# A change to a kernel

A Trainium2 kernel in raw Bass. Each change is traced through the code before it is run; then its result is given, and at the end why.

## The inputs

From the reference program:

~~~python
D_MODEL = 1024
BATCH = 1
SEQ = 512
DEPTH = 2
HEAD_DIM = 64
FOURIER_WIDTH = D_MODEL // 4
FOURIER_CH = HEAD_DIM
N_FOURIER_GROUPS = FOURIER_WIDTH // FOURIER_CH
ATTN_WIDTH = D_MODEL // 2
N_Q_HEADS = ATTN_WIDTH // HEAD_DIM
N_KV_HEADS = 2
KV_WIDTH = N_KV_HEADS * HEAD_DIM
MEM_WIDTH = D_MODEL // 4
N_MEM_HEADS = MEM_WIDTH // HEAD_DIM
N_MEM = 256
MIX_WIDTH = FOURIER_WIDTH + ATTN_WIDTH + MEM_WIDTH
IN_WIDTH = FOURIER_WIDTH + ATTN_WIDTH + 2 * KV_WIDTH + MEM_WIDTH
WINDOW = 128
BLOCK = 128
ROPE_THETA = 10000.0
D_FF = -(-8 * D_MODEL // (3 * 256)) * 256
EPS = 1e-6
NEG_INF = -1e30
D_FF_2 = 2816
NORM_EPS = 1e-6
LRU_WIDTH = 512
LRU_HEADS = 8
LRU_HEAD_DIM = LRU_WIDTH // LRU_HEADS
LRU_CONV_WIDTH = 4
LRU_C = 8.0
MLA_HEADS = 8
QK_NOPE_DIM = 64
QK_ROPE_DIM = 32
V_HEAD_DIM = 64
Q_LORA_RANK = 384
KV_LORA_RANK = 256
Q_BLOCK = 128
CONV_CH = 512
CONV_WIDTH = 31
N_BRANCH = 3
IN_A = 2 * LRU_WIDTH
IN_B = Q_LORA_RANK + KV_LORA_RANK + QK_ROPE_DIM
def setup_inputs(seed=0):
    out = dict(first_inputs(seed))
    for name, value in second_inputs(seed + 1).items():
        if name != "x":
            out[name + "_2"] = value
    return out
def setup_inputs(seed=0):
    import zlib
    import numpy as np
    out = dict(_drawn_inputs(seed))
    spreads = {}
    factors = {'sink': 8.0,
     'ffn1_norm_2': 8.0,
     'mix_norm_2': 4.463,
     'lru_conv_b_2': 2.886,
     'lru_b_gate_2': 25.369,
     'q_norm_2': 8.0,
     'kv_norm_2': 8.0,
     'conv_dw_b_2': 20.977,
     'conv_ln_g_2': 64.0,
     'conv_ln_b_2': 64.0,
     'conv_b_out_2': 47.665,
     'ffn2_norm_2': 8.0,
     'final_norm_2': 21.48,
     'b_in_2': 2.826}
    for name, (base, spread) in spreads.items():
        noise = np.random.default_rng([zlib.crc32(name.encode()), seed]).standard_normal(out[name].shape)
        drawn = base * np.exp(spread * noise) if base else spread * noise
        out[name] = __import__('jax').numpy.asarray(drawn.astype(out[name].dtype))
    for name, factor in factors.items():
        out[name] = (out[name] * factor).astype(out[name].dtype)
    return out
~~~

## The kernel

This version passes the check below. Parts that the changes do not touch are left out, as marked.

~~~python
from contextlib import ExitStack
import numpy as np
import concourse.bass as bass
from concourse import mybir
F32 = mybir.dt.float32
F32R = mybir.dt.float32r
I32 = mybir.dt.int32
ALU = mybir.AluOpType
ACT = mybir.ActivationFunctionType
P = 128
DEPTH = 2
SEQ = 512
# ... lines 13 to 52 left out
    at, columns = 0, {}
# ... lines 54 to 58 left out
    at = -(-at // P) * P
# ... lines 60 to 74 left out
            m[base + j + half, r] = -1.0
        else:
            m[base + j - half, r] = 1.0
    return m
CONSTS = {}
def constants():
    parts = []
    def add(name, a):
        wide = np.zeros((P, a.shape[1]), np.float32)
        wide[:a.shape[0]] = a
        CONSTS[name] = (sum(p.shape[1] for p in parts), a.shape[1])
        parts.append(wide)
    i = np.arange(P)
    add("ident", np.eye(P, dtype=np.float32))
    causal = np.where(i[None, :] <= i[:, None], 0.0, MASKED)
    add("causal", np.concatenate([np.zeros((P, 3 * P)), causal], axis=1))
    add("rot_pe", rotate_half(P, PE_DIM // 2))
    add("freq", rope_frequencies())
    before = np.where(i[None, :] >= i[:, None], 0.0, MASKED)
    add("window", np.concatenate([before, np.zeros((P, P)), causal], axis=1))
    rot = rotate_half(P, HEAD // 2)
    add("rot_q", rot)
    for j in range(2):
        dup = np.zeros((P, P), np.float32)
        dup[HEAD * j + i % HEAD, i] = 1.0
        add(f"dup{j}", dup)
        add(f"rot_k{j}", dup @ rot)
    n = np.arange(HEAD)
    ang = 2 * np.pi * ((n[:, None] * n[None, :]) % HEAD) / HEAD
    for name, m in (("dft_cos", np.cos(ang) / 8.0), ("dft_sin", -np.sin(ang) / 8.0)):
        add(name, np.kron(np.eye(2), m).astype(np.float32))
    return np.ascontiguousarray(np.concatenate(parts, axis=1).astype(np.float32))
def sequence_dft():
    n = np.arange(SEQ // 2)
    k = np.concatenate([np.arange(0, SEQ, 2), np.arange(1, SEQ, 2)])
    ang = 2 * np.pi * ((n[:, None] * k[None, :]) % SEQ) / SEQ
    return np.ascontiguousarray(
        (np.stack([np.cos(ang), np.sin(ang)], axis=1) / np.sqrt(SEQ)).astype(np.float32))
class Tally:
    wrong = []
    carrier = None
    def __init__(self, eng_name):
        self.eng_name = eng_name
        self.n, self.turn, self.per_turn = {}, None, {}
        self.unit = self.split = self.group = 0
    def apart(self, eng):
        if self.turn is not None:
            eng.sem_inc(self.carrier, 1)
    def one(self, name, by=1):
        self.n[name] = self.n.get(name, 0) + by
        return by
    def now(self, name):
        value = self.n.get(name, 0)
        if self.turn is not None and self.per_turn.get(name, 0):
            value = self.turn * self.per_turn[name] + value
        return value
    def next(self, name, by=1):
        self.one(name, by)
        return self.now(name)
    def turns(self, eng, first, end, per_turn, label):
        start = dict(self.n)
        eng.sem_inc(self.carrier, 1)
        with eng.Fori(first, end) as turn:
            self.per_turn = per_turn
            self.turn = turn
            for name, n in per_turn.items():
                self.n[name] = self.n.get(name, 0) - first * n
            shifted = dict(self.n)
            yield turn
            for name in set(self.n):
                made = self.n[name] - shifted.get(name, 0)
                if name in per_turn and made == 0:
                    self.n[name] = start.get(name, 0)
                    continue
                if made != per_turn.get(name, 0):
                    self.wrong.append((label, name, made, self.eng_name))
                self.n[name] = start.get(name, 0) + (end - first) * made
            self.turn = None
GROUPS = ((2, 3, 4, 5), (0, 1), (6, 7))
RANKS = ((3, 4), (0, 1, 2))
# ... lines 155 to 161 stand in the diff
COPY_AT = {key: n + 1 for n, key in enumerate(key for key in SEVEN_ORDER if key[1] not in ("P4", "P2"))}
LAST_USE = ("P1", "P1", "P7", "P7", "P6", "P6", "P4", "P4", "P2", "P5", "P3")
MIX_UNITS = (((2, 3, 4, 5), (0, 1, 6, 7)), ((2, 3, 4, 5), (0, 1, 6, 7)))
FF_FOURS = tuple(tuple(range(k, k + 4)) for k in range(0, FC - 2, 4))
FF_UNITS = (FF_FOURS + ((FC - 2, FC - 1),), ((FC - 2, FC - 1),) + FF_FOURS)
PER_TURN = {
    "ffn_in": {"lo_ready": 2, "raw_loaded0": 32, "raw_loaded1": 32},
    "ffn_out": {"hi_ready": 6, "lo_ready": 6, "piece_done": 6, "raw_loaded0": 96, "raw_loaded1": 96,
        "read_out0": 1, "read_out1": 1, "sq_ready": 4, "sq_used": 4},
    "w_out": {"hi_ready": 2, "lo_ready": 2, "piece_done": 2, "raw_loaded0": 32, "raw_loaded1": 32,
        "read_out0": 1, "read_out1": 1},
}
def two_blocks(nc, t, out):
    columns, n_param_tiles = param_columns()
    base = -(-nc.sbuf_base // 64) * 64
    top = [base]
    def place(name, shape, dt=F32, at=None):
        size = 4 * int(np.prod(shape[1:]))
        offset = top[0] if at is None else at
        if at is None:
            top[0] += -(-size // 32) * 32
        return nc.alloc_sbuf_tensor_at(name, shape, dt, offset=offset)
    KB = 1024
    ident = place("ident", [P, P])
    ones = place("ones", [P, P])
    rot_pe = place("rot_pe", [P, P])
    causal = place("causal", [P, SEQ])
    params = place("params", [P, n_param_tiles * P])
    freq = place("freq", [P, 2])
    stats = place("stats", [P, 4, 32])
    sinks = place("sinks", [P, DEPTH * WINDOW_HEADS])
    minus_sinks = place("minus_sinks", [P, DEPTH * WINDOW_HEADS])
    decay = place("decay", [P, 2, DEPTH * LC])
    tiny = place("tiny", [P, 6, DEPTH * LC])
    mean_sq = place("mean_sq", [P, len(GROUPS) * TC])
    minus_half = place("minus_half", [P, len(GROUPS) * TC])
    top[0] = -(-top[0] // LINE) * LINE
    rs = place("rs", [P, SEQ])
    BROADCASTS = top[0]
    rs_b = place("rs_b", [P, SEQ])
    final_gain = place("final_gain", [P, D], at=top[0])
    cosT = place("cosT", [P, SEQ])
    sinT = place("sinT", [P, SEQ])
    X = place("X", [P, 4, SEQ])
    xT = place("xT", [P, DC, SEQ])
    raw = place("raw", [P, 2, UNIT])
    W_HI = top[0]
    w_hi = place("w_hi", [P, 2, UNIT], F32R)
    W_LO = top[0]
    w_lo = place("w_lo", [P, 2, UNIT], F32R)
    w_sums = place("w_sums", [P, 2, UNIT], at=W_LO)
    ROWS_4 = 10 * P
    mla_prob = [place(f"mla_prob{i}", [P, ROWS_4], at=at)
                for i, at in enumerate((W_LO + 4 * UNIT, W_HI + 4 * UNIT, BROADCASTS, BROADCASTS + 4 * ROWS_4))]
    REGION_A = top[0]
    a_hi = place("a_hi", [P, DC, SEQ], F32R)
    a_lo = place("a_lo", [P, DC, SEQ], F32R)
    dft = place("dft", [P, TC // 2, 2, SEQ], at=REGION_A)
    ab = place("ab", [P, TC, SEQ], at=REGION_A + 16 * KB)
    rows = place("rows", [P, n_param_tiles, P], at=REGION_A)
    out_tok = place("out_tok", [P, TC, D], at=REGION_A)
    top[0] += LINE
    REGION_B = top[0]
    h_hi = place("h_hi", [P, FC, SEQ], F32R)
    top[0] += LINE
    H_LO = top[0]
    h_lo = place("h_lo", [P, FC, SEQ], F32R)
    x_tok = place("x_tok", [P, TC, D], at=REGION_B)
    y_tok = place("y_tok", [P, TC, D], at=REGION_B)
    HALF = SEQ // 2
    QUAD = 4 * P
    seven_x = place("seven_x", [P, 11, 4 * HALF], F32R, at=REGION_B + ODD)
    late_hi = place("late_hi", [P, 3, 4 * HALF], F32R, at=REGION_A + 20 * KB + ODD)
    more_hi = place("more_hi", [P, 5, QUAD], F32R, at=REGION_A)
    more_lo = place("more_lo", [P, 5, QUAD], F32R, at=REGION_A + 10 * KB)
    early_hi = place("early_hi", [P, 3, QUAD], F32R, at=H_LO + 32 * KB)
    early_lo = place("early_lo", [P, 3, QUAD], F32R, at=H_LO + 38 * KB)
    more_sums = place("more_sums", [P, 5, QUAD], at=REGION_A + 10 * KB)
    early_sums = place("early_sums", [P, 3, QUAD], at=H_LO + 38 * KB)
    x_sums = place("x_sums", [P, 11, 4 * HALF], at=REGION_B + ODD)
# ... lines 242 to 257 left out
        at = {"S1": 2 * slot, "S4": 2 * slot + 1, "A22": 4}[name]
# ... lines 259 to 263 left out
        at = ("S1", "S4").index(name)
# ... lines 265 to 283 left out
        at = b1[0]
        b1[0] += 4 * int(np.prod(shape[1:]))
        assert b1[0] <= top[0]
        return place(name, shape, dt, at=at)
# ... lines 288 to 354 left out
        for pair in range(MEM_HEADS // 2):
# ... lines 356 to 367 left out
    with stack:
        G = [stack.enter_context(nc.psum_tensor(f"products{i}", [P, 2, SEQ], F32)) for i in range(2)]
# ... lines 370 to 395 left out
        dve_step, act_step, pool_step = sem("dve_step"), sem("act_step"), sem("pool_step")
# ... lines 397 to 401 left out
        sums_ready, form_hi, form_lo = sem("sums_ready"), sem("form_hi"), sem("form_lo")
        c11_ready, c21_ready, c22_ready = sem("c11_ready"), sem("c21_ready"), sem("c22_ready")
# ... lines 404 to 463 left out
        SEVEN_TOTALS = {"seven_done": N_PRODUCTS, "part_copied": len(COPY_AT), "sums_ready": 2 * N_SEVEN,
                        "form_hi": 4 * N_SEVEN, "form_lo": 3 * N_SEVEN, "c11_ready": N_SEVEN, "c21_ready": N_SEVEN,
                        "c22_ready": N_SEVEN, "silu_ready": N_PAIRS, "h_ready": N_PAIRS}
# ... lines 467 to 471 left out
        def z_bank(pair):
            return G[pair][:, 0, 0:HALF]
        def y_bank(pair):
            return G[pair][:, 1, 0:HALF]
# ... lines 476 to 481 left out
        def up_tiles(v):
            return h_full[:, 2 * (N_PLAIN + v // 2):2 * (N_PLAIN + v // 2) + 2, :]
        def out_quarter(v, b, half):
            return (up_tiles(v) if v % 2 else gate_tiles(v))[:, b, half * HALF:(half + 1) * HALF]
        def p7_tile(v):
            return rs_b[:, v % 2 * HALF:(v % 2 + 1) * HALF]
# ... lines 488 to 590 left out
        def _(pe):
# ... lines 592 to 713 left out
            def seven():
# ... lines 715 to 717 left out
                for v, name in SEVEN_ORDER:
                    slot, pair = (first_unit + v) % 2, (first_group + v) % 2
                    if name == "P1":
                        w, x, out, starts = "A11", "B11", z_bank(pair), True
# ... lines 722 to 724 left out
                        else:
                            pe.wait_ge(part_copied, at["part_copied"] + COPY_AT[v - 2, "P3"])
                    elif name == "P7":
                        w, x, out, starts = "S3", "T3", y_bank(pair), True
# ... lines 729 to 731 left out
                    elif name == "P6":
                        w, x, out, starts = "S2", "T2", z_bank(pair), False
                        pe.wait_ge(part_copied, at["part_copied"] + COPY_AT[v, "P1"])
                    elif name == "P4":
                        w, x, out, starts = "A22", "T4", y_bank(pair), False
                        pe.wait_ge(part_copied, at["part_copied"] + COPY_AT[v, "P7"])
                        pe.wait_ge(lo_ready, c.next("lo_ready"))
                        c.unit += 1
                    elif name == "P2":
# ... lines 741 to 743 left out
                    elif name == "P5":
                        w, x, out, starts = "S1", "T1", z_bank(pair), False
                        pe.wait_ge(form_lo, at["form_lo"] + 3 * v + 3)
                        pe.wait_ge(part_copied, at["part_copied"] + COPY_AT[v, "P6"])
                    else:
                        w, x, out, starts = "S4", "B22", z_bank(pair), False
                        pe.wait_ge(part_copied, at["part_copied"] + COPY_AT[v, "P5"])
                    if v == 0:
                        pe.wait_ge(half_lo, halves + ("P1", "P7", "P6", "P4", "P2", "P5", "P3").index(name) + 1)
                    (wh, wl), (xh, xl) = w_form(w, v, slot), X_FORMS[x]
                    for k in range(4):
                        cut, part = slice(k * P, (k + 1) * P), slice(k * HALF, (k + 1) * HALF)
                        for q, (ww, xx) in enumerate(((wh, xh), (wh, xl), (wl, xh))):
                            mm = pe.matmul(out, ww[:, cut], xx[:, part], start=starts and k == 0 and q == 0,
                                           stop=name in ("P2", "P3", "P4") and k == 3 and q == 2, skip_group_check=True)
                    mm.then_inc(seven_done, 1)
                pe.wait_ge(part_copied, at["part_copied"] + COPY_AT[N_SEVEN - 2, "P3"])
                pe.wait_ge(c21_ready, at["c21_ready"] + N_SEVEN)
# ... lines 762 to 776 left out
            def ffn(post_norm, early=False, last_stage=False):
                full(fresh=True)
                full(hooks=sums_beside(early, ((0, 6), (1, 3))))
                for _ in range(2 * N_PLAIN - 2):
# ... lines 781 to 1089 left out
            for l in range(DEPTH):
# ... lines 1091 to 1127 left out
                def heads_piece(blocks, copied=False):
                    pair = c.group % 2
                    free = c.next(f"read_out{pair}")
                    if not copied:
# ... lines 1132 to 1160 left out
                for u in range(2):
# ... lines 1162 to 1165 left out
                    heads_piece([[(head_columns(k, QK, slice(0, 4), slice(HEAD, QK)), both(k)) for k in range(3)]],
                                copied=u == 1)
# ... lines 1168 to 1229 left out
        def _(act):
# ... lines 1231 to 1275 left out
                    act.activation(entry_squares[:, i, :], xT[:, i, :], ACT.Square).then_inc(sq_ready, 1)
                    c.one("sq_used")
            def squares_of_x():
                for i in range(DC):
                    if i >= 3:
                        act.wait_ge(sq_used, c.now("sq_used") - 2)
                    act.activation(X[:, (0, 2, 3)[i % 3], :], xT[:, i, :], ACT.Square).then_inc(sq_ready, 1)
                    c.one("sq_used")
            def high_and_square(chunks, gain):
                group_read()
                c.apart(act)
                for i in chunks if gain else ():
                    c.apart(act)
                    act.activation(a_hi[:, i, :], xT[:, i, :], ACT.Copy, scale=col(*gain, i)).then_inc(ah_ready, 1)
                for i in chunks:
                    if i >= 3:
                        act.wait_ge(sq_used, c.now("sq_used") - 2)
                    act.activation(X[:, (0, 2, 3)[i % 3], :], xT[:, i, :], ACT.Square).then_inc(sq_ready, 1)
                    c.one("sq_used")
            def seven():
                at = {name: c.now(name) for name in SEVEN_TOTALS}
                def begin_sums():
                    act.wait_ge(quarters_ready, c.next("quarters_ready"))
                    act.activation(x_sum("T1"), x_sum("B11"), ACT.Copy, scale=-1.0).then_inc(negated, 1)
                    act.activation(x_sum("T3"), x_sum("B12"), ACT.Copy, scale=-1.0).then_inc(negated, 1)
                    c.one("quarters_ready")
                def half_high(name):
                    act.activation(X_FORMS[name][0], x_sum(name), ACT.Copy).then_inc(half_hi, 1)
                def high_aa(v):
                    s = c.split % 2
                    c.split += 1
                    act.wait_ge(raw_loaded[s], c.next(f"raw_loaded{s}", 32))
                    if v >= 2:
                        act.wait_ge(seven_done, at["seven_done"] + SEVEN_AT[v - 2, "P2"])
                    whole = raw[:, s, :].rearrange("p (k b n) -> p k b n", b=2, n=P)[:, :, 0, :]
                    act.activation(quads_of(w_forms("AA", v, s)[0]), whole, ACT.Copy).then_inc(form_hi, 1)
                def high_sums(name, v, n):
                    act.wait_ge(sums_ready, at["sums_ready"] + 2 * v + n)
                    s = (c.split - 1) % 2
                    act.activation(w_forms(name, v, s)[0], w_pair_sum(name, v, s), ACT.Copy).then_inc(form_hi, 1)
                def high_a22(v):
                    s = (c.split - 1) % 2
                    if v >= 2:
                        act.wait_ge(seven_done, at["seven_done"] + SEVEN_AT[v - 1, "P4"])
                    act.activation(quads_of(w_form("A22", v, s)[0]), quarter(s, A22), ACT.Copy).then_inc(form_hi, 1)
                def copied(v, name, dst, src):
                    act.wait_ge(seven_done, at["seven_done"] + SEVEN_AT[v, name])
                    act.activation(dst, src, ACT.Copy).then_inc(part_copied, 1)
                def high_of_h(p):
                    act.wait_ge(h_ready, at["h_ready"] + p + 1)
                    act.wait_ge(seven_done, at["seven_done"] + SEVEN_AT[N_SEVEN - 1, LAST_USE[p]])
                    act.activation(h_hi[:, 2 * p:2 * p + 2, :], h_full[:, 2 * p:2 * p + 2, :], ACT.Copy).then_inc(hh_ready, 1)
                for i in range(N_PLAIN):
                    if i == 0:
                        unit_done()
                    else:
                        act.wait_ge(piece_done, c.next("piece_done"))
                        high_aa(0)
                        high_sums("SS", 0, 1)
                    group_read()
                    act.activation(X[:, 0:2, :], X[:, 0:2, :], ACT.Silu).then_inc(silu_ready, 1)
                    if i == 0:
                        unit_done()
                        begin_sums()
                        half_high("B11")
                        act.wait_ge(t3_landed, c.next("t3_landed", 16))
                        half_high("T3")
                        act.wait_ge(t1_landed, c.next("t1_landed", 16))
                        act.wait_ge(later_sums, c.next("later_sums"))
                        half_high("T2")
                        act.wait_ge(later_sums, c.next("later_sums"))
                        half_high("T4")
                    else:
                        high_sums("S1S4", 0, 2)
                        high_a22(0)
                    group_skipped()
                first = c.group
                for v in range(N_SEVEN + 2):
                    pair = (first + v) % 2
                    last = v == N_SEVEN - 1
# ... lines 1356 to 1362 stand in the diff
                    elif last:
                        act.wait_ge(seven_done, at["seven_done"] + SEVEN_AT[v - 1, "P2"])
                        split_hi()
                    if v < N_SEVEN:
                        if v and v % 2 == 0:
                            act.wait_ge(h_ready, at["h_ready"] + max(N_PLAIN, v // 2))
                        copied(v, "P1", out_quarter(v, 0, 0), z_bank(pair))
                    if v == 0:
                        act.wait_ge(piece_done, c.next("piece_done"))
                        half_high("B21")
                        half_high("T1")
                        copied(v, "P7", p7_tile(v), y_bank(pair))
# ... lines 1375 to 1385 stand in the diff
                        if v % 2:
                            for ready in (c11_ready, c21_ready, c22_ready):
                                act.wait_ge(ready, at[ready.name] + v)
                            act.wait_ge(part_copied, at["part_copied"] + COPY_AT[v - 1, "P3"])
                            act.activation(gate_tiles(v - 1), gate_tiles(v - 1), ACT.Silu).then_inc(silu_ready, 1)
                    if 0 < v < N_SEVEN:
# ... lines 1392 to 1397 stand in the diff
                        high_a22(v + 1)
                    if v == N_SEVEN:
                        high_of_h(3)
                        act.wait_ge(seven_done, at["seven_done"] + SEVEN_AT[N_SEVEN - 1, "P2"])
                        split_hi()
                for p in range(4, FC // 2):
                    high_of_h(p)
                for name in SEVEN_TOTALS:
                    c.one(name, SEVEN_TOTALS[name])
            def ffn(gain, l, post_norm, between=None, early=False, next_gain=None, squares=True, last=False):
                if not early:
                    operand_and_squares(gain, l)
                seven()
                if post_norm:
                    by_tokens(FF_UNITS)
                    return
                if last:
                    last_tokens()
                    return
                if between:
                    between[0]()
                for i in range(2) if next_gain else c.turns(act, 0, 2, PER_TURN["ffn_out"], "ffn_out"):
                    for j in range(2):
                        for u in range(3):
                            unit_done()
                            if between and i == j == 0:
                                between[1 + u]()
                        if next_gain:
                            high_and_square((4 * i + 2 * j, 4 * i + 2 * j + 1), next_gain)
                        else:
                            group_skipped()
            def by_tokens(halves):
                for half, (banks, units) in enumerate(zip(token_banks(c.group % 2), halves)):
                    for _ in units[1:]:
                        unit_done()
                    if not half:
                        act.wait_ge(tok_done, c.now("tok_done") + TC)
                        split_hi()
                    for t in range(TC):
                        act.wait_ge(tok_done, c.next("tok_done"))
                        act.activation(X[:, t, :], banks[t], ACT.Square,
                                       accum_out=stats[:, 0, half * TC + t:half * TC + t + 1]).then_inc(
                                           stat_ready, c.one("stat_ready"))
                    act.wait_ge(stat_ready, c.now("stat_ready"))
            def last_tokens():
                act.dma_start(final_gain[:], t["final_norm_2"].partition_broadcast(P)).then_inc(gain_loaded, 16)
                for half, units in enumerate(FF_UNITS):
                    for u in range(len(units) - 1):
                        act.wait_ge(piece_done, c.next("piece_done"))
                        if not half or u < len(units) - 2:
                            split_hi()
                        for m in {1: range(4), 3: range(4, 2 * TC)}.get(u, ()) if not half else ():
                            act.wait_ge(turned, n_param_tiles + DC + 1 + m)
                            act.activation(out_tok[:, m // 2, m % 2 * SEQ:(m % 2 + 1) * SEQ], (B4, B5, B6, B7)[m % 4][:],
                                           ACT.Copy).then_inc(tok_copied, 1)
                    if not half:
                        act.wait_ge(tok_done, c.now("tok_done") + TC)
                        split_hi()
                    for i in range(TC):
                        act.wait_ge(x_added, c.next("x_added"))
                        act.activation(X[:, i, :], out_tok[:, i, half * SEQ:(half + 1) * SEQ], ACT.Square,
                                       accum_out=stats[:, 0, half * TC + i:half * TC + i + 1]).then_inc(
                                           stat_ready, c.one("stat_ready"))
                    if not half:
                        act.wait_ge(stat_ready, c.now("stat_ready"))
            def latent_attention(leave):
                def exponentials(i, rows):
                    for r in rows if i < MLA_HEADS else ():
                        if r == row_order[0]:
                            act.wait_ge(m_ready, c.next("m_ready"))
                        tile, at = prob_of[i][:, mla_row(r)], 4 * i + r
                        e = act.activation(tile, tile, ACT.Exp, bias=stats[:, 3, at:at + 1], scale=QK ** -0.5,
                                           accum_out=stats[:, 1, at:at + 1])
                        if r == row_order[-1]:
                            e.then_inc(e_ready, 1)
                def turned(half, n):
                    act.wait_ge(t_ready, c.next("t_ready"))
                    act.activation(mla_turned[half][:, 0:n], mla_turn_bank(2 * pair + half)[:, 0:n], ACT.Copy).then_inc(pt_ready, 1)
                exponentials(0, row_order)
                exponentials(1, row_order)
# ... lines 1478 to 1621 left out
            for l in range(DEPTH):
# ... lines 1623 to 1710 left out
                def whole_piece(dst, blocks, done=None):
# ... lines 1712 to 1714 left out
                    copied = act.activation(dst, G[p][:, 0:blocks, :], ACT.Copy)
                    copied.then_inc(done or read_out[p], 1)
# ... lines 1717 to 1782 left out
        def _(dve):
# ... lines 1784 to 1959 left out
            def seven(gain, l):
# ... lines 1961 to 1977 left out
                def first_sums(v):
                    s = (c.split - 1) % 2
                    if v >= 2:
                        dve.wait_ge(seven_done, at["seven_done"] + SEVEN_AT[v - 2, "P6"])
                    s3, s2 = (quads_of(w_sum(name, v, s)) for name in ("S3", "S2"))
                    stepped(dve.tensor_tensor(s3, quarter(s, A11), quarter(s, A21), ALU.subtract))
                    settled()
                    dve.tensor_tensor(s2, quarter(s, A22), s3, ALU.subtract).then_inc(sums_ready, 1)
                def sum_s4(v):
                    s = (c.split - 1) % 2
                    if v >= 2:
                        dve.wait_ge(seven_done, at["seven_done"] + SEVEN_AT[v - 2, "P3"])
                    s2, s4 = (quads_of(w_sum(name, v, s)) for name in ("S2", "S4"))
                    dve.wait_ge(sums_ready, at["sums_ready"] + 2 * v + 1)
                    stepped(dve.tensor_tensor(s4, quarter(s, A12), s2, ALU.subtract))
# ... lines 1993 to 1996 left out
                def other_sums(v):
                    sum_s4(v)
                    sum_s1(v)
                def low_aa(v):
# ... lines 2001 to 2004 left out
                    if v >= 2:
                        dve.wait_ge(seven_done, at["seven_done"] + SEVEN_AT[v - 2, "P2"])
# ... lines 2007 to 2011 left out
                    if both:
                        dve.wait_ge(sums_ready, at["sums_ready"] + 2 * v + 2)
                    settled()
                    dve.tensor_tensor(lo, w_pair_sum(name, v, s), hi.bitcast(F32), ALU.subtract).then_inc(form_lo, 1)
                def low_a22(v, n=4):
                    s = (c.split - 1) % 2
                    hi, lo = w_form("A22", v, s)
                    dve.wait_ge(form_hi, at["form_hi"] + 4 * v + n)
                    if v >= 2:
                        dve.wait_ge(seven_done, at["seven_done"] + SEVEN_AT[v - 1, "P4"])
                    dve.tensor_tensor(quads_of(lo), quarter(s, A22), quads_of(hi).bitcast(F32), ALU.subtract).then_inc(lo_ready, 1)
                def with_p7(v):
                    dve.wait_ge(part_copied, at["part_copied"] + COPY_AT[v, "P5"])
                    out = out_quarter(v, 1, 1)
                    dve.tensor_tensor(out, out, p7_tile(v), ALU.add).then_inc(c22_ready, 1)
                def with_p4(v, pair):
                    dve.wait_ge(part_copied, at["part_copied"] + COPY_AT[v, "P6"])
                    dve.wait_ge(seven_done, at["seven_done"] + SEVEN_AT[v, "P4"])
                    out = out_quarter(v, 1, 0)
                    dve.tensor_tensor(out, out, y_bank(pair), ALU.add).then_inc(c21_ready, 1)
                def with_p2(v, pair):
                    dve.wait_ge(seven_done, at["seven_done"] + SEVEN_AT[v, "P2"])
                    out = out_quarter(v, 0, 0)
                    dve.tensor_tensor(out, out, w_bank(pair), ALU.add).then_inc(c11_ready, 1)
                def gated(v):
                    dve.wait_ge(silu_ready, at["silu_ready"] + N_PLAIN + v // 2 + 1)
                    dve.wait_ge(part_copied, at["part_copied"] + COPY_AT[v, "P3"])
                    for ready in (c11_ready, c21_ready, c22_ready):
                        dve.wait_ge(ready, at[ready.name] + v + 1)
                    dve.tensor_tensor(up_tiles(v), up_tiles(v), gate_tiles(v), ALU.mult).then_inc(h_ready, 1)
                def low_of_h(p):
                    dve.wait_ge(hh_ready, c.next("hh_ready"))
                    two = slice(2 * p, 2 * p + 2)
                    dve.tensor_tensor(h_lo[:, two, :], h_full[:, two, :], h_hi[:, two, :].bitcast(F32),
                                      ALU.subtract).then_inc(hl_ready, c.one("hl_ready"))
                def plain_gated(i, p):
                    dve.wait_ge(silu_ready, at["silu_ready"] + i + 1)
                    dve.wait_ge(read_out[p], c.now(f"read_out{p}"))
                    dve.tensor_tensor(h_full[:, 2 * i:2 * i + 2, :], X[:, 2:4, :], X[:, 0:2, :], ALU.mult).then_inc(h_ready, 1)
                for i in range(N_PLAIN):
                    if i:
                        dve.wait_ge(later_sums, c.now("later_sums"))
                        for name in ("T2", "T4"):
                            half_low(name)
                    if i:
                        piece()
                        next_weights()
                        first_sums(0)
                        low_aa(0)
                    scaled(X[:, 0:2, :], group(), rs)
                    if i == 0:
                        halves(0, (1, 6))
                        halves(4, (8, 10))
                        c.one("quarters_ready", 2)
                    else:
                        other_sums(0)
                        low_sums("SS", 0, 2)
                        low_sums("S1S4", 0, 3)
                        low_a22(0)
                    piece()
                    p = group()
                    scaled(X[:, 2:4, :], p, rs)
                    if i < N_PLAIN - 1:
                        plain_gated(i, p)
                    if i == 0:
                        split_lo()
                        dve.wait_ge(quarters_ready, c.now("quarters_ready"))
                        half_low("B11")
                        dve.wait_ge(t1_landed, c.next("t1_landed", 16))
                        dve.tensor_tensor(x_sum("T2"), x_sum("B22"), x_sum("T1"), ALU.subtract).then_inc(
                            later_sums, c.one("later_sums"))
                        dve.wait_ge(later_sums, c.now("later_sums"))
                        dve.tensor_tensor(x_sum("T4"), x_sum("B21"), x_sum("T2"), ALU.subtract).then_inc(
                            later_sums, c.one("later_sums"))
                        half_low("T3")
                half_low("B21")
                half_low("T1")
                first, plain_pair = c.group, p
                for v in range(N_SEVEN):
                    pair = (first + v) % 2
# ... lines 2092 to 2102 stand in the diff
                        low_sums("S1S4", 1, 4)
                        with_p2(0, pair)
                        continue
                    if last:
                        split_lo()
                    else:
                        next_weights()
                        first_sums(v + 1)
# ... lines 2111 to 2123 stand in the diff
                    if not last:
                        low_sums("S1S4", v + 1, 3)
                        low_a22(v + 1)
                    else:
                        low_of_h(1)
                        low_of_h(2)
                    with_p2(v, pair)
                with_p7(N_SEVEN - 1)
                gated(N_SEVEN - 1)
                low_of_h(3)
                split_lo()
                for p in range(4, FC // 2):
                    low_of_h(p)
                for name in SEVEN_TOTALS:
                    c.one(name, SEVEN_TOTALS[name])
            def ffn(gain, l, post, scale, between=None, early=False, next_gain=None, squares=True, last=False):
                if not early:
                    sum_entry_squares()
                inverse_rms(rs, D, meanwhile=third_unit)
                seven(gain, l)
                dve.wait_ge(h_ready, c.now("h_ready"))
                if post:
                    by_tokens(FF_UNITS, post, l, next_gain)
                    return
                if last:
                    last_tokens(scale)
                    return
                if not between:
                    begin_sum()
                for i in range(2):
                    for j in range(2):
                        for u in range(3):
                            piece()
                            split_lo()
                            if between and i == j == 0:
                                between[u]()
                                if u == 2:
                                    begin_sum()
                            if u == 0 and i + j:
                                low_and_square((4 * i + 2 * j - 2, 4 * i + 2 * j - 1), next_gain)
                        p = group()
                        x2 = xT[:, bass.ds(i * 4 + 2 * j, 2), :]
                        taken(dve.scalar_tensor_tensor(x2, G[p][:], scale, x2, ALU.mult, ALU.add), p)
                for p in range(2):
                    dve.wait_ge(read_out[p], c.now(f"read_out{p}"))
                low_and_square((DC - 2, DC - 1), next_gain)
            def latent_attention(leave, beside, first_other, rest_of_other):
                def maxima(i, rows):
                    four = slice(4 * i, 4 * i + 4)
                    for r in rows if i < MLA_HEADS else ():
                        n = (r + 1) * P
                        dve.wait_ge(s_ready, c.next("s_ready"))
                        c.apart(dve)
                        dve.tensor_tensor_reduce(
                            prob_of[i][:, mla_row(r)], score_banks[r][:, 0:n], causal[:, SEQ - n:SEQ],
                            1.0, -3.0e38, ALU.add, ALU.max,
                            stats[:, 0, 4 * i + r:4 * i + r + 1]).then_inc(row_read, c.one("row_read"))
                        if r == row_order[-1]:
                            dve.wait_ge(row_read, c.now("row_read"))
                            dve.tensor_scalar(stats[:, 3, four], stats[:, 0, four], -QK ** -0.5, None,
                                              ALU.mult).then_inc(m_ready, 1)
                def scale(h):
                    if h < MLA_HEADS:
                        four = slice(4 * h, 4 * h + 4)
                        dve.wait_ge(e_ready, c.next("e_ready"))
                        c.apart(dve)
                        stepped(dve.reciprocal(stats[:, 2, four], stats[:, 1, four]))
                        settled()
                        for r in row_order:
                            tile = prob_of[h][:, mla_row(r)]
                            scaled_row = dve.tensor_scalar(tile, tile, stats[:, 2, 4 * h + r:4 * h + r + 1], None, ALU.mult)
                        scaled_row.then_inc(p_ready, c.one("p_ready"))
                maxima(0, row_order)
                first_other()
                maxima(1, row_order)
                scale(0)
                maxima(2, row_order)
                scale(1)
                rest_of_other()
                for pair in range(MLA_HEADS // 2):
# ... lines 2204 to 2898 left out
~~~

## The check

Each version is built for the chip and then run in the instruction-level simulator with its race detector on. The run must end, and the outputs must be finite and agree with the reference within bounds. A version can fail by a data race, a semaphore race, a deadlock, NaN or inf, wrong values, a read of memory that it has not written, or a refusal by the build. The simulator fills memory that was never written with NaN and refuses most reads of bytes that still belong to an earlier tile.

## Change 1, to the kernel above

~~~diff
--- before.py
+++ after.py
@@ -155,7 +155,7 @@
 N_PLAIN = 2
 N_SEVEN = 2 * (FC // 2 - N_PLAIN)
 SEVEN_ORDER = [(v - (name == "P3"), name) for v in range(N_SEVEN + 1)
-               for name in ("P1", "P7", "P3", "P6", "P4", "P2", "P5")
+               for name in (("P1", "P7", "P3", "P6", "P4") + (("P5", "P2") if v == N_SEVEN - 1 else ("P2", "P5")))
                if (v < N_SEVEN or name == "P3") and (v or name != "P3")]
 SEVEN_AT = {key: n + 1 for n, key in enumerate(SEVEN_ORDER)}
 N_PRODUCTS = len(SEVEN_ORDER)
@@ -1356,7 +1356,7 @@
                     if v == N_SEVEN:
                         for p in (0, 1, 2):
                             high_of_h(p)
-                    if 1 <= v <= N_SEVEN:
+                    if 2 <= v <= N_SEVEN:
                         copied(v - 1, "P5", out_quarter(v - 1, 1, 1), z_bank(1 - pair))
                     if 0 < v < N_SEVEN - 1:
                         high_aa(v + 1)
@@ -1375,11 +1375,12 @@
                         high_aa(1)
                         copied(v, "P6", out_quarter(v, 1, 0), z_bank(pair))
                         half_high("B22")
+                    if v == 1:
+                        copied(v, "P7", p7_tile(v), y_bank(pair))
                     if v < N_SEVEN - 1:
                         high_sums("SS", v + 1, 1)
-                    if 0 < v < N_SEVEN:
-                        if v >= 2:
-                            act.wait_ge(c22_ready, at["c22_ready"] + v - 1)
+                    if 1 < v < N_SEVEN:
+                        act.wait_ge(c22_ready, at["c22_ready"] + v - 1)
                         copied(v, "P7", p7_tile(v), y_bank(pair))
                     if 1 <= v <= N_SEVEN:
                         copied(v - 1, "P3", out_quarter(v - 1, 0, 1), z_bank(1 - pair))
@@ -1392,6 +1393,7 @@
                         copied(v, "P6", out_quarter(v, 1, 0), z_bank(pair))
                     if v == 0:
                         high_a22(1)
+                        copied(0, "P5", out_quarter(0, 1, 1), z_bank(pair))
                     if v < N_SEVEN - 1:
                         high_sums("S1S4", v + 1, 2)
                     if 0 < v < N_SEVEN - 1:
@@ -2092,11 +2094,11 @@
                     last = v == N_SEVEN - 1
                     if v == 0:
                         next_weights()
+                        first_sums(1)
                         low_aa(1)
-                        first_sums(1)
-                        sum_s4(1)
                         low_sums("SS", 1, 2, both=False)
                         half_low("B22")
+                        sum_s4(1)
                         sum_s1(1)
                         low_a22(1, 3)
                         with_p4(0, pair)
@@ -2111,13 +2113,13 @@
                     with_p7(v - 1)
                     if not last:
                         low_aa(v + 1)
-                    if v == 1:
-                        plain_gated(N_PLAIN - 1, plain_pair)
                     if v % 2 == 0:
                         gated(v - 1)
                     if not last:
                         other_sums(v + 1)
                         low_sums("SS", v + 1, 2)
+                        if v == 1:
+                            plain_gated(N_PLAIN - 1, plain_pair)
                     else:
                         low_of_h(0)
                     with_p4(v, pair)
~~~

### Trace

1. The diff, in order.
 - `SEVEN_ORDER`: in the last unit only, P5 goes before P2; `SEVEN_AT` and `COPY_AT` are derived from it.
 - ACT, `copied(v - 1, "P5", ...)`: now starts at trip 2 instead of trip 1 (`z_bank`, `part_copied`).
 - ACT, P7 of unit 1: copied before `high_sums("SS", 2, 1)`; later units keep their `c22_ready` wait.
 - ACT trip 0: adds `copied(0, "P5", ...)` after `high_a22(1)`.
 - DVE trip 0: `first_sums(1)` before `low_aa(1)`; `sum_s4(1)` moves behind `low_sums("SS", 1, 2, both=False)` and `half_low("B22")`. Buffers are the weight sums and low forms; semaphores `sums_ready`, `form_lo`, `dve_step`.
 - DVE trip 1: `plain_gated(1, plain_pair)` moves after `low_sums("SS", 2, 2)`.

2. The order table. `D_FF` is 2816, so there are 22 chunks of 128, FC // 2 = 11 and N_SEVEN = 18. Trip 0 gives P1, P7, P6, P4, P2, P5 at 1 to 6. Trip 1 gives P1, P7, P3(0), P6, P4, P2, P5 at 7 to 13. Trip 17 gives P1, P7, P3(16), P6, P4, P5, P2, and then P3(17). `COPY_AT` excludes P4 and P2, so the swap does not change it: P1(0)=1, P7(0)=2, P6(0)=3, P5(0)=4, P1(1)=5, P7(1)=6, P3(0)=7, P6(1)=8, P5(1)=9.

3. Does ACT still copy in that order? Trip 0: P1, P7, P6, then the new P5. Trip 1: P5 is skipped, then P1, P7, P3(0), P6. Trip 2 starts with P5(1). That is 1 to 9 as tabled, so every `part_copied` threshold keeps its meaning. The bank is right too: trip 0 uses `z_bank(pair)`, and the old trip 1 used `1 - pair`, the same bank.

4. Can the early P5(0) copy block? It waits for `seven_done` at 6. PE runs P5(0) after `form_lo` reaches 3, made in the plain pieces, after P6(0) is copied, and after `half_lo` reaches 6. Low halves are made as B11, T3, T2, T4, B21, T1, so six exist before the DVE loop. On ACT, `high_sums("SS", 1, 1)` comes first and waits for `sums_ready` 3, made by `first_sums(1)`, now earlier on DVE. DVE's `low_aa(1)` needs a high form that ACT makes by `high_aa(1)` earlier in trip 0. The printed waits form no cycle here.

5. P7 of unit 1: it writes `p7_tile(1)`, the other half of `rs_b` from unit 0's tile, so the missing `c22_ready` wait is the same exemption as the former `if v >= 2`. It waits for `seven_done` at 8. P1(1) and P7(1) do not depend on `high_sums("SS", 2, 1)`, and moving the copy earlier only frees the bank sooner.

6. The last unit. P5(17) waits for `COPY_AT[17, "P6"]` and accumulates into `z_bank`; P2 comes behind it. ACT's `high_of_h(8)` waits for `LAST_USE[8] = "P2"`, now the later product, and pair 9 waits for P5; both thresholds follow the table. DVE's `with_p2(17)` waits by key. The PE waits in lines 741 to 743 are left out, so P2's own conditions cannot be read.

7. `plain_gated(1, ...)` at DVE trip 1 now comes after `low_sums("SS", 2, 2)`. That needs ACT's `high_sums("SS", 2, 1)` in trip 1, which waits for `sums_ready` 5 from `first_sums(2)`, earlier on DVE. ACT waits for `h_ready` of `max(2, 1)` = 2 only at trip 2. No circular wait appears.

8. Now the reordered sums of unit 1. `sum_s4` computes `s4 = A12 - s2`, reading S2 through `w_sum("S2", 1, s)`. The question is whether S2 is still whole once `low_sums("SS", 1, 2, both=False)` has run. That call writes `lo` from `w_pair_sum(name, v, s)` minus the high form. Storage: `w_lo = place("w_lo", [P, 2, UNIT], F32R)` and `w_sums = place("w_sums", [P, 2, UNIT], at=W_LO)`, the same bytes and shape. The other sum/low pairs alias likewise: `more_lo`/`more_sums` at REGION_A + 10 KB, `early_lo`/`early_sums` at H_LO + 38 KB.

9. Could S2's sum sit at other bytes than SS's low form? The raw view `(k b n)` with b = 2, n = 128 and eight contraction chunks gives UNIT = 2048, four quads of 512. Each slot of `w_lo` therefore has room for the low forms of A11, A12, S2 and S3. The index helpers are partly left out, but in a plain piece `first_sums(0)` precedes `low_aa(0)` and `other_sums(0)` reads S2 after it, so S2 cannot lie in the AA half. Within a slot of `w_sums` that leaves the SS half, exactly where `lo` goes. The printed ordering agrees: everywhere else `other_sums` precedes `low_sums("SS", ...)`, and the old trip 0 had `sum_s4(1)` before it.

10. Trip 0 after the change: `first_sums(1)` writes S3 and S2 and brings `sums_ready` to 3. `low_aa(1)` follows. `low_sums("SS", 1, 2, both=False)` skips the `sums_ready` 4 wait, settles, and overwrites S2 and S3 with their residuals, incrementing only `form_lo`. After `half_low("B22")`, `sum_s4(1)` waits for `sums_ready` 3, already met, and reads S2's bytes.

11. Does anything order that read behind the overwrite? The `settled()` in `low_sums` stands before its write. `sum_s4` waits on neither `form_lo` nor a step of that write. ACT's `half_high("B22")`, on which `half_low` depends, precedes ACT's own SS(1) work and does not wait for this `form_lo`. The body of `half_low` is unseen, but a settle on `dve_step` would not cover that write, which increments `form_lo`, unless a stepped instruction came after it. Is queue order enough? The Trainium skill, on the Vector engine, states that the DRAIN between operations does not make a same-engine read-after-write safe without a semaphore. The kernel follows that: `stepped`/`settled` between S3 and S2, and DVE waiting on its own `sums_ready` in `sum_s4`. The write and the read are therefore unordered.

12. Even in strict order the read gets the residual of S2, so S4 of unit 1 becomes about A12 instead of A12 - S2. S4 feeds P3(1) and one output quarter, a finite but large error. ACT's high copy of S2 is made beforehand and is unaffected.

13. Weighing. The copies, order table and `plain_gated` move close on printed lines. `sum_s4(1)` is a fault on every schedule. It is met first as an unordered access to the S2 bytes in `w_lo`/`w_sums`, in the first feed-forward's trip 0, long before the outputs are compared. The forecast is a failure reported as a data race; if same-engine order were accepted, wrong values would follow.

Verdict before the run: it fails with a data race (chance of passing: 6 in 100).

### Result

The version failed with a data race.

~~~text
RaceCondition: Single-core race (core 0)
READ(w_sums_72) without proper synchronization with prior op WRITE(w_lo_71) which is DVE instruction #430, but this READ is only synchronized with DVE instructions through #428.
Prior Instruction I-26995 : DVE TensorTensor wait:S[dve_step]>=116 out=[dt.float32r@w_lo_71_set+1024:[[4096, 128], [1, 1024]]] in=[dt.float32@w_sums_72_set+1024:[[4096, 128], [1, 1024]], dt.float32@w_hi_70_set+1024:[[4096, 128], [1, 1024]]] op=AluOpType.subtract  update:S[form_lo]++1
Current Instruction I-26999 : DVE TensorTensor wait:S[sums_ready]>=3 out=[dt.float32@more_sums_93_set+512:[[2560, 128], [1, 512]]] in=[dt.float32@raw_69_set+1024:[[4096, 128], [256, 4], [1, 128]], dt.float32@w_sums_72_set+1536:[[4096, 128], [1, 512]]] op=AluOpType.subtract  update:S[dve_step]++1
~~~

## Trying a fix

Steps 8 to 11 found it: I-26995, `low_sums("SS", 1, 2, both=False)`, writes w_lo_71 elements 1024 to 2047, and I-26999, `sum_s4(1)`, reads S2 there at w_sums_72+1536. A repair must restore that read before the overwrite, because waiting on `form_lo` would deliver the residual.

~~~diff
--- before.py
+++ after.py
@@ -2097,7 +2097,7 @@
                         first_sums(1)
                         low_aa(1)
+                        sum_s4(1)
                         low_sums("SS", 1, 2, both=False)
                         half_low("B22")
-                        sum_s4(1)
                         sum_s1(1)
                         low_a22(1, 3)
~~~

`sum_s4(1)` now reads S2 after its `sums_ready` 3 wait, and the `settled()` in `low_sums` follows that stepped read before the overwrite. Every count stays the same, and the order matches the later trips. The remaining risk is a fault hidden so far: the early P5 and P7 copies, the delayed `plain_gated`, or the left-out waits of P2 in the last unit. The printed waits of these close, so a pass is likely. Chance of passing: 87 in 100.

The patched version passed the check.

The pass confirms that the reordered pair is now ordered in the simulator; the patched version was not run on a chip. The patch cures the fault and gives up one moved line; the rest of the change stays, tested only together. The forecast's "the order matches the later trips" holds for `sum_s4` alone: there `other_sums` also runs `sum_s1` before `low_sums`, while here `sum_s1(1)` stays behind it.

## Why change 1 failed

The change moved the read of S2 in `sum_s4(1)` behind the write of `low_sums("SS", 1, 2, both=False)` to the same bytes, and the message reports that the read is not synchronized with that write. The Trainium skill states the rule: program order on the Vector engine does not make a same-engine read-after-write safe. Here a wait alone would not repair it, since the write destroys the value that the read needs.

Before the change, `sum_s4(1)` read S2 while it was intact, and its `stepped` with the `settled()` in `low_sums` kept the overwrite behind that read.

A chip would be harmed as well, though not run: even in strict order S4 of unit 1 is wrong by the code alone.

The trace in hindsight. The forecast was right, and steps 8 to 11 decided it. The recount gives N_SEVEN 18, thresholds 1 to 13 for the first products, 1 to 9 for the copies, and `sums_ready` 3 and 5. The message settles step 9, whose place for S2 was inferred because index helpers are left out: offset 1536 with a row of 4096 gives UNIT 2048 and the last quad of the slot. It also settles the doubt in step 11 about the unseen body of `half_low`: it did not order the pair. Step 6 left P2's unseen waits open; the patched version keeps that reorder and passes in the simulator. The wrong value of step 12 was not run.

To carry over. When a read moves past another instruction, compare the byte ranges of both, also where differently named tensors are placed over the same bytes. A read that needs the old bytes must stay ahead of the overwrite, in an order that the engine or a wait ensures; a read that needs the new bytes must wait for the write's completion.
